# A change to a kernel

A Trainium2 kernel in raw Bass. Each change is traced through the code before it is run; then its result is given, and at the end why.

## The inputs

From the reference program:

~~~python
D_MODEL = 1024
BATCH = 1
SEQ = 1024
DEPTH = 1
CHUNK = 64
D_MIX = D_MODEL
D_CONV = D_MIX // 2
CONV_GROUPS = 8
CONV_WIDTH = 31
HEAD_DIM = 64
N_HEADS = (D_MIX - D_CONV) // HEAD_DIM
N_KV = 2
GROUP = N_HEADS // N_KV
WINDOW = 128
WINDOW_CHUNKS = WINDOW // CHUNK
IN_COLS = 2 * D_CONV + N_HEADS * HEAD_DIM + 2 * N_KV * HEAD_DIM
N_EXPERTS = 32
TOP_K = 4
D_FF = D_MODEL
SWIGLU_LIMIT = 7.0
SWIGLU_ALPHA = 1.702
EXPERT_BLOCK = 128
EPS = 1e-5
kernel_name = "hybrid_conformer_swa_sink_moe_block"
_drawn_inputs = setup_inputs
def setup_inputs(seed: int = 0) -> dict:
    key = jax.random.key(seed)
    ks = jax.random.split(key, 20)
    f32 = jnp.float32
    nrm = lambda k, shape, s: jax.random.normal(k, shape, f32) * s
    return {
        "x": nrm(ks[0], (BATCH, SEQ, D_MODEL), 1.0),
        "norm1_g": 1.0 + nrm(ks[1], (D_MODEL,), 0.02),
        "w_in": nrm(ks[2], (D_MODEL, IN_COLS), D_MODEL ** -0.5),
        "conv_w": nrm(ks[3], (CONV_WIDTH, D_CONV), CONV_WIDTH ** -0.5),
        "conv_b": nrm(ks[4], (D_CONV,), 0.02),
        "conv_ln_g": 1.0 + nrm(ks[5], (D_CONV,), 0.02),
        "conv_ln_b": nrm(ks[6], (D_CONV,), 0.02),
        "q_norm_g": 1.0 + nrm(ks[7], (HEAD_DIM,), 0.02),
        "k_norm_g": 1.0 + nrm(ks[8], (HEAD_DIM,), 0.02),
        "sinks": nrm(ks[9], (N_HEADS,), 1.0),
        "w_out": nrm(ks[10], (D_MIX, D_MODEL), D_MIX ** -0.5),
        "norm2_g": 1.0 + nrm(ks[11], (D_MODEL,), 0.02),
        "router_w": nrm(ks[12], (D_MODEL, N_EXPERTS), D_MODEL ** -0.5),
        "router_b": nrm(ks[13], (N_EXPERTS,), 0.01),
        "w1": nrm(ks[14], (N_EXPERTS, D_MODEL, 2 * D_FF), D_MODEL ** -0.5),
        "b1": nrm(ks[15], (N_EXPERTS, 2 * D_FF), 0.02),
        "w2": nrm(ks[16], (N_EXPERTS, D_FF, D_MODEL), D_FF ** -0.5),
        "b2": nrm(ks[17], (N_EXPERTS, D_MODEL), 0.02),
    }
def setup_inputs(seed=0):
    import zlib
    import numpy as np
    out = dict(_drawn_inputs(seed))
    spreads = {}
    factors = {'q_norm_g': 6.055, 'k_norm_g': 3.577, 'sinks': 4.121, 'b1': 5.498, 'b2': 6.289}
    for name, (base, spread) in spreads.items():
        noise = np.random.default_rng([zlib.crc32(name.encode()), seed]).standard_normal(out[name].shape)
        drawn = base * np.exp(spread * noise) if base else spread * noise
        out[name] = __import__('jax').numpy.asarray(drawn.astype(out[name].dtype))
    for name, factor in factors.items():
        out[name] = (out[name] * factor).astype(out[name].dtype)
    return out
~~~

## The kernel

This version passes the check below. Parts that the changes do not touch are left out, as marked.

~~~python
from contextlib import ExitStack
import numpy as np
import concourse.bass as bass
from concourse import mybir
P = 128
SEQ, D = 1024, 1024
NT = SEQ // P
KD = D // P
D_CONV, WIDTH = 512, 31
CT = D_CONV // P
PAD = WIDTH - 1
HD, NH, NKV = 64, 8, 2
GROUP = NH // NKV
QKV = NH * HD + 2 * NKV * HD
CHUNK = 64
WIN = 3 * CHUNK
NE, TOPK, FF = 32, 4, 1024
MT = FF // P
SLOTS = 256
WIDTHS = [128, 136, 144, 152, 176, 192, 256]
TQ = 64
QMAX = NE + SEQ * TOPK // SLOTS
ROW = D + NE
# ... lines 24 to 29 stand in the diff
    ALU, ACT, AX = mybir.AluOpType, mybir.ActivationFunctionType, mybir.AxisListType
    ds = bass.ds
    x2 = x.rearrange("b s d -> (b s) d")
# ... lines 33 to 36 left out
    with ExitStack() as ctx:
        ctx.enter_context(nc.allow_non_contiguous_dma(reason="small constants"))
        def sb(name, shape, dt=f32):
            return ctx.enter_context(nc.sbuf_tensor(name, shape, dt))
# ... lines 41 to 58 left out
        g1 = part(120, 2, SLOTS)
        sg = part(122, 2, SLOTS)
# ... lines 61 to 72 left out
        qT = part(7.5, GROUP, P)
        S = part(9.5, NH, WIN)
# ... lines 75 to 94 left out
        kT = part(176.5, CHUNK + SEQ)
# ... lines 96 to 101 left out
        ones_f = sb("ones_f", [P, P])
# ... lines 103 to 109 left out
        qcol = sb("qcol", [P, 1])
# ... lines 111 to 139 left out
        rkd = sb("rkd", [P, NT, NE])
        rank = sb("rank", [P, NT, NE])
        cum = sb("cum", [P, 2, 16 + NE])
# ... lines 143 to 157 stand in the diff
        idxf = sb("idxf", [P, 2])
        spots = sb("spots", [P, 2, 4])
        idx_q = sb("idx_q", [P, 8], i32)
        copies = sb("copies", [P, P])
        quad = sb("quad", [P, 4])
        quad_id = sb("quad_id", [P, 1])
        lnv = sb("lnv", [P, 2, NT // 2])
        lnr = sb("lnr", [P, 2, NT // 2])
        b1c = sb("b1c", [P, 2 * MT])
# ... lines 167 to 169 left out
        bank = [ctx.enter_context(nc.psum_tensor(f"bank{b}", [P, HALF], f32)) for b in range(8)]
# ... lines 171 to 176 left out
        b2_in, ident_ready, consts = sem("b2_in"), sem("ident_ready"), sem("consts")
# ... lines 178 to 183 left out
        qt_mm, qt_ev, s_mm, s_ev = sem("qt_mm"), sem("qt_ev"), sem("s_mm"), sem("s_ev")
        m_ready, e_ready, p_ready = sem("m_ready"), sem("e_ready"), sem("p_ready")
        pt_mm, pt_ev, o_mm, o_ev = sem("pt_mm"), sem("pt_ev"), sem("o_mm"), sem("o_ev")
# ... lines 187 to 197 left out
        rank_mm, diag_ready, tab_mm, tab_ready = (sem(n) for n in ("rank_mm", "diag_ready", "tab_mm", "tab_ready"))
        w1_in = [sem(f"w1_in{c}") for c in range(2)]
        w2_in = [sem(f"w2_in{c}") for c in range(2)]
        oh_ready, idx_mm, idx_ready = sem("oh_ready"), sem("idx_mm"), sem("idx_ready")
        gath_in = [sem(f"gath_in{h}") for h in range(2)]
        first_tok_ready = sem("first_tok_ready")
        quad_in, gate_in, g2_in, spots_ready, spread_mm, idx_q_ready = (sem(n) for n in (
            "quad_in", "gate_in", "g2_in", "spots_ready", "spread_mm", "idx_q_ready"))
        xt_mm, xt_ev, cur_ready = sem("xt_mm"), sem("xt_ev"), sem("cur_ready")
        hid_mm, hid_free, g1_ready, sg_ready, sg_free, act_ready = (sem(n) for n in (
            "hid_mm", "hid_free", "g1_ready", "sg_ready", "sg_free", "act_ready"))
        y_mm, yT_ev, yt_mm, yt_ev = sem("y_mm"), sem("yT_ev"), sem("yt_mm"), sem("yt_ev")
        added = [sem(f"added{i}") for i in range(2)]
        pool_past = sem("pool_past")
        dve_own, act_own, pool_own, dve_loop = sem("dve_own"), sem("act_own"), sem("pool_own"), sem("dve_loop")
# ... lines 213 to 236 left out
        def load_b2(sp, e):
            src = b2[e:e + 1, :] if isinstance(e, int) else b2[ds(e, 1), :]
            sp.dma_start(b2_rows, src.to_broadcast([P, D])).then_inc(b2_in, 16)
        @block.sync
        def _(sp):
# ... lines 242 to 262 left out
            for g in range(NKV):
                lo = D_CONV + g * GROUP * HD
                sp.dma_start(w_o[g * HD:(g + 1) * HD, CT:KD, :],
                             w_out[lo:lo + GROUP * HD, :].rearrange("(j p) n -> p j n", p=HD)).then_inc(wo_in, 16)
            sp.wait_ge(conv_done, 2)
            sp.dma_start(g2_row, norm2_g.rearrange("(o n) -> o n", o=1).to_broadcast([P, D])).then_inc(g2_in, 16)
            for t in range(NT):
# ... lines 270 to 272 left out
                if t == 3:
                    sp.wait_ge(pt_ev, 3 * NT)
# ... lines 275 to 286 left out
                sp.wait_ge(gath_in[h], 16)
            for c in range(2):
# ... lines 289 to 295 stand in the diff
                    sp.wait_ge(hid_mm, q * MT + (4 * c + 4 - MT))
                    load_w1(sp, c, e)
# ... lines 298 to 308 left out
        def gather_first(pool):
            pool.wait_ge(idx_ready, 1)
            pool.sem_inc(pool_past, 1)
# ... lines 312 to 315 left out
        def gather_gates(pool):
            for h in range(2):
                pool.indirect_dma_start(out=gsel[:, h, :], out_offset=None, in_=gates_d,
                                        in_offset=bass.IndirectOffsetOnAxis(ap=idx_next[:, h:h + 1], axis=0)
                                        ).then_inc(gate_in, 16)
        def gather_quads(pool, n):
            pool.wait_ge(idx_q_ready, n)
            pool.sem_inc(pool_past, 1)
# ... lines 324 to 327 left out
        def add_rows(pool, h, rows):
            n = rows.shape[0]
            pool.indirect_dma_start(out=out2, out_offset=bass.IndirectOffsetOnAxis(ap=idx_cur[0:n, h:h + 1], axis=0),
                                    in_=rows, in_offset=None, compute_op=ALU.add).then_inc(added[h], 16)
        @block.gpsimd
        def _(pool):
            own = [0]
            def link(ins):
                own[0] += 1
                ins.then_inc(pool_own, 1)
                pool.wait_ge(pool_own, own[0])
# ... lines 339 to 345 left out
            pool.sem_inc(ident_ready, 1)
# ... lines 347 to 367 left out
            pool.sem_inc(consts, 1)
            def glu(i):
                pool.wait_ge(glu_ev, 2 * (i + 1))
                c, h = divmod(i, 2)
                pool.tensor_tensor(zT[:, c, PAD + h * HALF:PAD + (h + 1) * HALF], sigb[:, i % 2, :],
                                   valb[:, i % 2, :], ALU.mult).then_inc(z_ready, 1)
# ... lines 374 to 400 left out
            link(pool.memset(zeros, 0.0))
            for i in range(2):
# ... lines 403 to 414 stand in the diff
                    pool.wait_ge(added[i], q * 16 + 16)
                pool.sem_inc(pool_past, 1)
                add_rows(pool, 0, ytok[:, 0, :])
                with pool.If(over < 1):
# ... lines 419 to 421 left out
            for i in range(2):
                pool.wait_ge(added[i], n_pass * 16 + 16)
            pool.wait_ge(gate_in, n_pass * 32 + 32)
# ... lines 425 to 434 stand in the diff
            def take_y(b):
                a.wait_ge(yt_mm, q2 + b + 1)
                if b == 0:
                    a.wait_ge(cur_ready, q + 1)
                    for i in range(2):
                        a.wait_ge(added[i], q * 16 + 16)
                lo = b * HALF
                a.activation(ytok[:, 0, lo:lo + HALF], bank[4 + b][:], ACT.Copy, scale=gate_cur[:, 0:1])
                a.activation(ytok[:, 1, lo:lo + HALF], bank[7][:], ACT.Copy, scale=gate_cur[:, 1:2]
                             ).then_inc(yt_ev, 1)
            def take_rows(b):
                a.wait_ge(yt_mm, q2 + b + 1)
                a.sem_inc(y_mm, KD // 2)
                if b == 0:
                    a.wait_ge(cur_ready, q + 1)
                    for i in range(2):
                        a.wait_ge(added[i], q * 16 + 16)
                a.activation(ytok[:, 0, b * HALF:(b + 1) * HALF], bank[4 + b][:], ACT.Copy,
# ... lines 453 to 461 stand in the diff
                take_yT(6)
                take_yT(7)
                take_y(1)
        @block.scalar
        def _(a):
            own = [0]
            def link(ins):
                own[0] += 1
                ins.then_inc(act_own, 1)
                a.wait_ge(act_own, own[0])
            def rows(v, n):
                return v.rearrange("(r c) -> r c", r=n)
            small = [(rows_b1, b1.rearrange("e (m c) -> (e m) c", c=P).rearrange("(g r) c -> r g c", r=P)),
                     (rw[:], router_w.rearrange("(k p) e -> p k e", p=P)),
                     (sink[:], rows(sinks, 1).to_broadcast([P, NH])),
                     (rb[:], rows(router_b, 1).to_broadcast([P, NE]))]
# ... lines 478 to 499 left out
            def take_gate(i, src):
                if i >= 2:
                    a.wait_ge(z_ready, i - 1)
                a.activation(sigb[:, i % 2, :], src[:], ACT.Sigmoid).then_inc(glu_ev, 1)
            def take_val(i, src):
                a.activation(valb[:, i % 2, :], src[:], ACT.Copy).then_inc(glu_ev, 1)
            def tap_zero(i):
                c, h = divmod(i, 2)
                a.wait_ge(z_ready, i + 1)
                a.activation(cT[:, c, h * HALF:(h + 1) * HALF], zT[:, c, h * HALF:(h + 1) * HALF], ACT.Identity,
                             scale=col(CW + c * WIDTH), bias=col(CB + c)).then_inc(first_tap, 1)
# ... lines 511 to 526 left out
            def take_qT(s):
                a.wait_ge(qt_mm, s + 1)
                a.activation(qT, bank[6][:].rearrange("p (j q) -> p j q", j=GROUP), ACT.Copy, scale=col(QG))
                a.activation(kT[:, CHUNK + s * P:CHUNK + (s + 1) * P], bank[7][:, 0:P], ACT.Copy, scale=col(KG)
                             ).then_inc(qt_ev, 1)
            def take_scores(s):
                if s == 0:
                    a.wait_ge(s_clear, 1)
# ... lines 535 to 542 stand in the diff
                    a.activation(S[CHUNK:P, 2 * b:2 * b + 2, CHUNK:], src[CHUNK:P, :, CHUNK:], ACT.Copy,
                                 scale=HD ** -0.5).then_inc(s_ev, 1)
            def exps(s):
# ... lines 546 to 552 left out
            def normalize(s):
                a.wait_ge(e_ready, s + 1)
                a.wait_ge(rden_ready, s + 1)
                for h in range(NH):
                    p_ = prob[:, h, CHUNK:]
                    last = a.activation(p_, p_, ACT.Copy, scale=rden[:, h:h + 1])
                last.then_inc(p_ready, 1)
            def take_PT(s):
                for g in range(NKV):
                    a.wait_ge(pt_mm, 3 * s + g + 1)
                    a.activation(PTc[:, g * GROUP:(g + 1) * GROUP, :],
                                 bank[g][:].rearrange("p (j q) -> p j q", j=GROUP), ACT.Copy).then_inc(pt_ev, 1)
                a.wait_ge(pt_mm, 3 * s + 3)
                a.activation(PTp, bank[older_bank(s)][:].rearrange("p (j q) -> p j q", j=NH), ACT.Copy
                             ).then_inc(pt_ev, 1)
            def take_o(s):
                a.wait_ge(o_mm, s + 1)
                a.activation(aT[:, :, s * P:(s + 1) * P], bank[o_bank(s)][:].rearrange("p (j q) -> p j q", j=GROUP), ACT.Copy
                             ).then_inc(o_ev, 1)
# ... lines 572 to 577 left out
            def swish(h):
                for c in range(CT):
                    a.wait_ge(cn_done, CT * h + c + 1)
                    src = cT[:, c, h * HALF:(h + 1) * HALF]
                    a.activation(src, src, ACT.Silu, bias=col(LB + c), scale=col(LG + c)).then_inc(mix_ready, 1)
# ... lines 583 to 663 left out
            for i in range(4):
                a.wait_ge(xt_mm, i + 1)
                for k in (2 * i, 2 * i + 1):
                    last = a.activation(xT[:, k, :], bank[6 + i % 2][:, (k % 2) * SLOTS:(k % 2 + 1) * SLOTS], ACT.Copy)
# ... lines 668 to 674 stand in the diff
        OWN = 32
        def take_codes(v):
            return v.tensor_copy(idf[:], bank[6][:, 0:4])
        def take_idx(v, dst):
            codes = idf[:].rearrange("p (h c) -> p c h", c=2)
            return v.scalar_tensor_tensor(dst, codes[:, 0], float(P), codes[:, 1], ALU.mult, ALU.add)
        def dve_pass(v, q, e, e_next, prep, one_hots):
            q8 = v.snap(q * 8)
            q32 = v.snap(q * OWN)
            own = [0]
            def link(ins):
                own[0] += 1
                ins.then_inc(dve_loop, 1)
                v.wait_ge(dve_loop, q32 + own[0])
            link(v.tensor_copy(b1c[:], b1T[:, ds(e * (2 * MT), 2 * MT)]))
            def hidden_a(m):
                r = m % 2
                if m >= 2:
                    v.wait_ge(act_ready, q8 + (m - 1))
                v.wait_ge(hid_mm, q8 + m + 1)
                v.tensor_scalar(g1[:, r, :], bank[r][:, 0:SLOTS], b1c[:, m:m + 1], LIMIT, ALU.add, ALU.min
                                ).then_inc(g1_ready, 1)
                v.tensor_scalar(l1[:, r, :], bank[r][:, SLOTS:], b1c[:, MT + m:MT + m + 1], LIMIT + 1.0,
                                ALU.add, ALU.min).then_inc(hid_free, 1)
            def hidden_b(m):
                r = m % 2
                v.wait_ge(sg_ready, q8 + m + 1)
                own[0] += 1
                v.tensor_tensor(tt[:, r, :], g1[:, r, :], sg[:, r, :], ALU.mult).then_inc(dve_loop, 1)
                v.wait_ge(dve_loop, q32 + own[0])
# ... lines 705 to 710 stand in the diff
                if m < MT - 1:
# ... lines 712 to 737 stand in the diff
                ins = v.transpose(xT[:, :, g * 32:(g + 1) * 32], gath_q[:, g, :].rearrange("p (k r) -> p k r", k=KD))
                if g % 2 == 1:
                    ins.then_inc(xt_ev, 1)
            v.sem_inc(dve_loop, OWN - own[0])
            v.wait_ge(b2_in, q * 16 + 16)
            for b in range(2):
                v.wait_ge(yt_ev, q * 2 + b + 1)
                for h in range(2):
                    y = ytok[:, h, b * HALF:(b + 1) * HALF]
                    last = v.scalar_tensor_tensor(y, b2_rows[:, b * HALF:(b + 1) * HALF], gate_cur[:, h:h + 1], y,
                                                  ALU.mult, ALU.add)
            last.then_inc(y_ready, 1)
        @block.vector
        def _(v):
            own = [0]
            def link(ins):
                own[0] += 1
                ins.then_inc(dve_own, 1)
                v.wait_ge(dve_own, own[0])
# ... lines 757 to 759 left out
            def norm_x(t):
                v.wait_ge(xrs, t + 1)
                v.tensor_scalar(xin[:, t, :], xin[:, t, :], rs[:, 0, t:t + 1], None, ALU.mult).then_inc(u_ready, 1)
            def take_uT(g):
                h, k = divmod(g, KD)
                v.wait_ge(ut_mm, g + 1)
                v.tensor_scalar(uT[:, k, h * HALF:(h + 1) * HALF], bank[7][:], col(G1 + k), None, ALU.mult
# ... lines 767 to 776 left out
            link(v.tensor_reduce(fold[:], ident[:].rearrange("p (g e) -> p e g", g=4), AX.X, ALU.add))
            v.tensor_copy(copies[:].rearrange("p (q e) -> p q e", q=4), fold[:].unsqueeze(1).to_broadcast([P, 4, NE])
                          ).then_inc(fold_ready, 1)
# ... lines 780 to 785 stand in the diff
            v.wait_ge(b1_mm, 1)
            link(v.tensor_copy(b1T[:], bank[5][:]))
            b1v = b1T[:].rearrange("p (e s) -> p e s", e=NE)
            v.tensor_scalar_add(b1v[:, :, MT:], b1v[:, :, MT:], 1.0).then_inc(b1_done, 1)
# ... lines 790 to 796 left out
            def tap(c, lo, hi, j):
# ... lines 798 to 802 left out
                if c == CT - 1 and j == WIDTH - 1:
                    v.sem_inc(conv_done, 1)
# ... lines 805 to 809 left out
            def norm_qk(s, blocks):
# ... lines 811 to 821 left out
                v.tensor_tensor(qn[:, GROUP], qs[:, HALF:HALF + P].rearrange("p (g d) -> p g d", g=NKV),
                                r[:, NH:10].unsqueeze(2).to_broadcast([P, NKV, HD]), ALU.mult).then_inc(qn_ready, 1)
            def softmax_a(s):
                v.wait_ge(s_ev, 4 * s + 4)
# ... lines 826 to 838 left out
            def deviation(h):
                v.wait_ge(var_mm, h + 1)
                v.tensor_scalar_add(lnv[:, h, :], bank[4][:, 0:NT // 2], EPS).then_inc(lvar, 1)
            def rescale(h):
                v.wait_ge(ln_mm, h + 1)
                v.wait_ge(cen_done, CT * (h + 1))
                for c in range(CT):
                    t_ = cT[:, c, h * HALF:(h + 1) * HALF]
                    v.tensor_tensor(t_, t_, bank[4][:], ALU.mult).then_inc(cn_done, 1)
            some_taps(16, EARLY)
            norm_qk(0, EARLY)
            for s in ATTN:
# ... lines 851 to 860 stand in the diff
                    some_taps(4, blocks)
                if s >= 1:
# ... lines 863 to 874 left out
            def residual(t, sides=(0, 1)):
# ... lines 876 to 878 left out
                for b in sides:
                    v.wait_ge(wo_mm, 2 * t + b + 1)
                    v.tensor_tensor(hb[:, t % 4, b * HALF:(b + 1) * HALF], bank[mixed_bank(t) + b][:],
                                    xh[:, t % 2, b * HALF:(b + 1) * HALF], ALU.add).then_inc(h_ready if b else h_half, 1)
# ... lines 883 to 893 left out
            def route(t):
# ... lines 895 to 911 left out
                v.tensor_scalar(vrow[:, t % 2, D:ROW], gg[:], gs[:, 2:3], None, ALU.mult).then_inc(gate_ready, 1)
# ... lines 913 to 932 left out
            link(v.scalar_tensor_tensor(rka[:, :, 0], tokid[:], nE[:, 0:1], pos_mm[:, :, 0], ALU.add, ALU.subtract))
            link(v.tensor_tensor(rkd[:, :, 0], pos_mm[:, :, 0], rka[:, :, 0], ALU.subtract))
            link(v.tensor_tensor(rkd[:, :, 0], rkd[:, :, 0], Mf[:, :, 0], ALU.mult))
            link(v.tensor_tensor(r8[:], rka[:, :, 0], rkd[:, :, 0], ALU.add))
            def prep(ranks, base):
                return v.tensor_scalar(r8[:], ranks, base, None, ALU.subtract)
            def one_hots():
                for t in range(NT):
                    last = v.tensor_scalar(onehot[:, t, :], iota_s[:], r8[:, t:t + 1], None, ALU.is_equal)
                last.then_inc(oh_ready, 1)
            one_hots()
            v.tensor_copy(pos[:], pos_mm)
# ... lines 945 to 951 stand in the diff
            for i in range(5):
                k = 1 << i
                link(v.tensor_tensor(cum[:, (i + 1) % 2, 16:], cum[:, i % 2, 16:], cum[:, i % 2, 16 - k:16 + NE - k],
                                     ALU.add))
            last_pass = cum[:, 1, 16:]
            link(v.tensor_scalar(tb[:, 0, :], last_pass, qcol[:], None, ALU.is_le))
            link(v.tensor_tensor(tb[:, 1, :], tb[:, 0, :], last_pass, ALU.mult))
            v.tensor_reduce(tc[:, 0:1], tb[:, 0, :], AX.X, ALU.add)
            link(v.tensor_reduce(tc[:, 1:2], tb[:, 1, :], AX.X, ALU.max))
            link(v.tensor_scalar(tb[:, 0, :], iota_e[:], tc[:, 0:1], None, ALU.is_equal))
            link(v.tensor_tensor(tb[:, 1, :], tb[:, 0, :], nE[:], ALU.mult))
            v.tensor_reduce(tc[:, 2:3], tb[:, 1, :], AX.X, ALU.add)
            link(v.tensor_tensor(tc[:, 3:4], qcol[:], tc[:, 1:2], ALU.subtract))
            link(v.tensor_scalar_mul(tc[:, 3:4], tc[:, 3:4], float(SLOTS)))
            link(v.tensor_tensor(tc[:, 4:5], tc[:, 2:3], tc[:, 3:4], ALU.subtract))
            link(v.tensor_scalar(tb[:, 0, 0:len(WIDTHS) - 1], limits[:], tc[:, 4:5], None, ALU.is_lt))
            link(v.tensor_reduce(tc[:, 5:6], tb[:, 0, 0:len(WIDTHS) - 1], AX.X, ALU.add))
# ... lines 969 to 975 stand in the diff
            link(v.tensor_scalar(t1(AT), t1(VALID), -float(TQ), float(TQ), ALU.mult, ALU.add))
            link(v.tensor_tensor(t1(TIER), t1(TIER), t1(AT), ALU.add))
            v.tensor_scalar(diag[:, 0:TQ], of_pass, t1(TIER), None, ALU.mult).then_inc(diag_ready, 1)
            v.wait_ge(tab_mm, 1)
            link(v.tensor_copy(hits, bank[1][:, 0:TQ]))
            link(v.tensor_scalar(circ, hits, hits[:, 0:1], None, ALU.subtract))
            link(v.tensor_scalar(keys, circ, 0.0, float(len(WIDTHS)), ALU.is_lt, ALU.mult))
            link(v.tensor_tensor(circ, circ, keys, ALU.add))
            link(v.scalar_tensor_tensor(keys, circ, float(TQ), iota_q[:], ALU.mult, ALU.add))
            link(v.tensor_tensor(circ, keys, of_pass, ALU.mult))
            link(v.tensor_reduce(t1(OWN_KEY), circ, AX.X, ALU.add))
            link(v.tensor_scalar(circ, keys, t1(OWN_KEY), None, ALU.is_lt))
# ... lines 988 to 1008 stand in the diff
            link(v.tensor_tensor(rka[:], rka[:], nE[:].unsqueeze(1).to_broadcast([P, NT, NE]), ALU.add))
            link(v.tensor_tensor(rkd[:], pos[:], rka[:], ALU.subtract))
            link(v.tensor_tensor(rkd[:], rkd[:], Mf[:], ALU.mult))
            link(v.tensor_tensor(rank[:], rka[:], rkd[:], ALU.add))
# ... lines 1013 to 1019 stand in the diff
                dve_pass(v, q, e, e_next, prep, one_hots)
        def pe_pass(pe, q, n, slots_to_tokens):
            mm = pe.matmul
            q2, q4, q8 = pe.snap(q * 2), pe.snap(q * 4 + 4), pe.snap(q * 8)
            q16, q32 = pe.snap(q * 16 + 16), pe.snap(q * 32 + 32)
            for m in range(MT):
                if m % 4 == 0:
                    pe.wait_ge(w1_in[m // 4], q32)
                pe.wait_ge(hid_free, q8 + m + 1)
                for side in range(2):
                    lo = side * FF + m * P
                    for k in range(KD):
                        if m == 0 and side == 0 and k == 0:
                            pe.wait_ge(xt_ev, q4)
                        last = mm(bank[m % 2][:, side * SLOTS:side * SLOTS + n],
# ... lines 1035 to 1043 stand in the diff
            def down(d, ms):
                if 0 in ms:
                    if d % 4 == 0:
                        pe.wait_ge(w2_in[d // 4], q16)
                    pe.wait_ge(yT_ev, q8 + d + 1)
                for m in ms:
                    if d == 0 or (d == 1 and m == MT - 1):
                        pe.wait_ge(act_ready, q8 + m + 1)
                    last = mm(bank[2 + d % 2][:, 0:n],
                              w2_sb[:, m, d * P:(d + 1) * P], act[:, m, 0:n],
                              start=m == 0, stop=m == MT - 1)
                if MT - 1 in ms:
                    last.then_inc(y_mm, 1)
            def trans_y(d):
                pe.wait_ge(yT_ev, q8 + d + 3)
# ... lines 1059 to 1067 left out
            def down_rows(b, ms):
# ... lines 1069 to 1071 left out
                for m in ms:
                    if b == 0:
                        pe.wait_ge(act_ready, q8 + m + 1)
# ... lines 1075 to 1094 left out
        def _(pe):
            mm = pe.matmul
# ... lines 1097 to 1130 left out
                gated(i, 1, bank[2 * i + 1])
                gated(i, 0, bank[2 * i]).then_inc(glu_mm, 1)
            pe.wait_ge(wcv_in[1], 32)
# ... lines 1134 to 1140 stand in the diff
                gated(unit_of(s), 0, bank[7]).then_inc(val_mm, 1)
            def proj_q(s):
                if s == 0:
# ... lines 1144 to 1147 left out
                for k in range(KD):
                    last = mm(bank[4][:], uT[:, k, s * P:(s + 1) * P], w_qkv[:, k, 0:HALF], start=k == 0,
                              stop=k == KD - 1)
                last.then_inc(q_mm, 1)
            def proj_kv(s):
# ... lines 1153 to 1157 left out
                for k in range(KD):
                    last = mm(bank[5][:, 0:2 * P], uT[:, k, s * P:(s + 1) * P], w_qkv[:, k, HALF:QKV], start=k == 0,
                              stop=k == KD - 1)
                last.then_inc(kv_mm, 1)
            def trans_q(s):
# ... lines 1163 to 1166 left out
                for j in range(GROUP):
# ... lines 1168 to 1170 left out
                pe.transpose(bank[7][:, 0:P], flat[:, GROUP, :], ident[:]).then_inc(qt_mm, 1)
            def scores(s):
# ... lines 1173 to 1188 stand in the diff
                    for j in range(GROUP):
                        last = pe.transpose(bank[g][:, j * P:(j + 1) * P], prob[:, g * GROUP + j, P:2 * P], ident[:])
# ... lines 1191 to 1199 left out
            def weigh_v(s):
                pe.wait_ge(pt_ev, 3 * s + 3)
                for g in range(NKV):
                    o = bank[o_bank(s)][g * HD:(g + 1) * HD, :]
                    last = mm(o, vv[:, s, g * HD:(g + 1) * HD], PTc[:, g * GROUP:(g + 1) * GROUP, :],
# ... lines 1205 to 1210 left out
            def out_half(t, part_, sides=(0, 1), ins=range(CT)):
                if part_ == 0:
                    if t == 0:
                        pe.wait_ge(wo_in, 48)
                        pe.wait_ge(qt_ev, NT)
                        pe.wait_ge(o_ev, 1)
                    if t == 1:
                        pe.wait_ge(s_ev, 4 * NT)
                        pe.wait_ge(o_ev, 2)
                    if t == 2:
                        pe.wait_ge(pt_ev, 3 * NT)
                        pe.wait_ge(o_ev, NT)
                    if t >= 3:
                        pe.wait_ge(h_ready, t - 1)
                for b in sides:
                    for i in ins:
                        src = (aT if part_ == 0 else cT)[:, i, t * P:(t + 1) * P]
                        k = i + (CT if part_ == 0 else 0)
                        last = mm(bank[mixed_bank(t) + b][:], src, w_o[:, k, b * HALF:(b + 1) * HALF],
                                  start=part_ == 0 and i == 0, stop=part_ == 1 and i == CT - 1)
                    if part_ == 1 and CT - 1 in ins:
                        last.then_inc(wo_mm, 1)
            def mean_sum(h, lo, hi):
                if lo == 0:
                    pe.wait_ge(kv_ev, NT)
                    pe.wait_ge(consts, 1)
# ... lines 1237 to 1254 left out
            def spread(h):
                pe.wait_ge(lrs, h + 1)
                for t in range(NT // 2):
                    last = pe.transpose(bank[4][:, t * P:(t + 1) * P], lnr[:, h, t:t + 1].to_broadcast([P, P]), ident[:])
# ... lines 1259 to 1261 left out
            for s in ATTN:
# ... lines 1263 to 1271 left out
                if s + 1 < NT:
                    proj_q(s + 1)
# ... lines 1274 to 1282 stand in the diff
                if unit_of(s) is not None:
                    val_unit(s)
# ... lines 1285 to 1289 left out
            def fold_logits(u):
                pe.wait_ge(lt_ev, u + 1)
                mm(bank[6][:, P:P + NE], lgT[:], fold[:], start=True, stop=True).then_inc(lg_mm, 1)
            def turn_rows(u, sides=(0, 1)):
                if u == 0:
                    pe.wait_ge(cn_done, 2 * CT)
                if u == 1:
                    pe.wait_ge(o_ev, NT)
# ... lines 1298 to 1359 left out
            def slots_to_tokens(n):
# ... lines 1361 to 1365 left out
                last.then_inc(idx_mm, 1)
            slots_to_tokens(1)
            pe.wait_ge(diag_ready, 1)
            mm(bank[1][:, 0:TQ], ones_f[:], diag[:, 0:TQ], start=True, stop=True).then_inc(tab_mm, 1)
# ... lines 1370 to 1377 left out
            for h in range(2):
                pe.wait_ge(first_tok_ready, h + 1)
# ... lines 1380 to 1396 stand in the diff
                        pe_pass(pe, q, n, slots_to_tokens)
# ... lines 1398 to 1407 stand in the diff
def kernel(**inputs):
    import concourse.bacc as bacc
# ... lines 1410 to 1420 left out
~~~

## The check

Each version is built for the chip and then run in the instruction-level simulator with its race detector on. The run must end, and the outputs must be finite and agree with the reference within bounds. A version can fail by a data race, a semaphore race, a deadlock, NaN or inf, wrong values, a read of memory that it has not written, or a refusal by the build. The simulator fills memory that was never written with NaN and refuses most reads of bytes that still belong to an earlier tile.

## Change 1, to the kernel above

~~~diff
--- before.py
+++ after.py
@@ -24,6 +24,7 @@
 LIMIT, ALPHA, EPS = 7.0, 1.702, 1e-5
 NEG = -1.0e30
 HALF = 512
+BANK_PAIRS = ((0, 2), (1, 3))
 def hybrid_block(nc, x, norm1_g, w_in, conv_w, conv_b, conv_ln_g, conv_ln_b, q_norm_g, k_norm_g, sinks,
                  w_out, norm2_g, router_w, router_b, w1, b1, w2, b2, out):
     f32, bf16, i32, u32 = mybir.dt.float32, mybir.dt.bfloat16, mybir.dt.int32, mybir.dt.uint32
@@ -143,15 +144,16 @@
         tb = sb("tb", [P, 3, NE])
         tc = sb("tc", [P, 16])
         limits = sb("limits", [P, len(WIDTHS) - 1])
-        diag = sb("diag", [P, 5 * TQ + 4])
+        diag = sb("diag", [P, 4 * TQ + 4])
         iota_q = sb("iota_q", [P, TQ])
         trow = sb("trow", [P, 3, TQ])
-        tabI = sb("tabI", [P, 4 * TQ + 4], i32)
+        tabI = sb("tabI", [P, 3 * TQ + 4], i32)
         baseB = sb("baseB", [P, 64])
         r8 = sb("r8", [P, NT])
         idf = sb("idf", [P, 4])
         idx_next = sb("idx_next", [P, 2], i32)
         first_rows = sb("first_rows", [2, 2], i32)
+        idx_pass = sb("idx_pass", [P, 2], i32)
         idx_cur = sb("idx_cur", [P, 2], i32)
         gate_cur = sb("gate_cur", [P, 2])
         gsel = sb("gsel", [P, 2, NE])
@@ -289,7 +291,7 @@
                 load_w2(sp, c, 0)
             load_b2(sp, 0)
             sp.wait_ge(tab_ready, 1)
-            n_pass = sp.value_load(tabI[0:1, 4 * TQ:4 * TQ + 1], min_val=NE, max_val=QMAX)
+            n_pass = sp.value_load(tabI[0:1, 3 * TQ:3 * TQ + 1], min_val=NE, max_val=QMAX)
             with sp.Fori(1, n_pass) as q:
                 e = sp.value_load(tabI[0:1, ds(q, 1)], min_val=0, max_val=NE - 1)
                 for c in range(2):
@@ -403,12 +405,13 @@
                 pool.indirect_dma_start(out=out2, out_offset=bass.IndirectOffsetOnAxis(ap=first_rows[:, i:i + 1], axis=0),
                                         in_=zeros, in_offset=None, compute_op=ALU.add).then_inc(added[i], 16)
             pool.wait_ge(tab_ready, 1)
-            n_pass = pool.value_load(tabI[0:1, 4 * TQ:4 * TQ + 1], min_val=NE, max_val=QMAX)
+            n_pass = pool.value_load(tabI[0:1, 3 * TQ:3 * TQ + 1], min_val=NE, max_val=QMAX)
             with pool.Fori(0, n_pass) as q:
                 over = pool.value_load(tabI[0:1, ds(q + TQ, 1)])
-                pool.wait_ge(cur_ready, q + 1)
                 pool.wait_ge(xt_ev, q * 4 + 4)
                 gather_quads(pool, q + 1)
+                pool.wait_ge(cur_ready, q + 1)
+                pool.sem_inc(pool_past, 1)
                 gather_gates(pool)
                 pool.wait_ge(y_ready, q + 1)
                 for i in range(2):
@@ -425,10 +428,11 @@
         def act_pass(a, q, over):
             q8 = a.snap(q * 8)
             q2 = a.snap(q * 2)
-            for m in range(MT):
-                a.wait_ge(g1_ready, q8 + m + 1)
-                a.wait_ge(sg_free, q8 + m + 1)
-                a.activation(sg[:, m % 2, :], g1[:, m % 2, :], ACT.Sigmoid, scale=ALPHA).then_inc(sg_ready, 1)
+            def sigmoids():
+                for m in range(MT):
+                    a.wait_ge(g1_ready, q8 + m + 1)
+                    a.wait_ge(sg_free, q8 + m + 1)
+                    a.activation(sg[:, m % 2, :], g1[:, m % 2, :], ACT.Sigmoid, scale=ALPHA).then_inc(sg_ready, 1)
             def take_yT(d):
                 a.wait_ge(y_mm, q8 + d + 1)
                 a.activation(yT[:, d, :], bank[2 + d % 2][:, 0:SLOTS], ACT.Copy).then_inc(yT_ev, 1)
@@ -453,9 +457,11 @@
                              scale=gate_cur[:, 0:1]).then_inc(yt_ev, 1)
                 a.sem_inc(yT_ev, KD // 2)
             with a.If(over < 1):
+                sigmoids()
                 take_rows(0)
                 take_rows(1)
             with a.Else():
+                sigmoids()
                 for d in range(6):
                     take_yT(d)
                 take_y(0)
@@ -535,8 +541,8 @@
                 else:
                     a.wait_ge(e_ready, s)
                 lo = CHUNK if s == 0 else 0
-                for b in range(4):
-                    a.wait_ge(s_mm, 4 * s + b + 1)
+                for n, b in enumerate(BANK_PAIRS[0] + BANK_PAIRS[1]):
+                    a.wait_ge(s_mm, 4 * s + n + 1)
                     src = bank[b][:, 0:2 * WIN].rearrange("p (h w) -> p h w", h=2)
                     a.activation(S[0:CHUNK, 2 * b:2 * b + 2, lo:2 * CHUNK], src[0:CHUNK, :, lo:2 * CHUNK], ACT.Copy,
                                  scale=HD ** -0.5)
@@ -668,7 +674,7 @@
                 last.then_inc(xt_ev, 1)
             a.sem_inc(yT_ev, 2)
             a.wait_ge(tab_ready, 1)
-            n_pass = a.value_load(tabI[0:1, 4 * TQ:4 * TQ + 1], min_val=NE, max_val=QMAX)
+            n_pass = a.value_load(tabI[0:1, 3 * TQ:3 * TQ + 1], min_val=NE, max_val=QMAX)
             with a.Fori(0, n_pass) as q:
                 over = a.value_load(tabI[0:1, ds(q + 64, 1)])
                 act_pass(a, q, over)
@@ -705,6 +711,8 @@
                 v.sem_inc(sg_free, 1)
                 v.scalar_tensor_tensor(act[:, m, :], l1[:, r, :], 1.0 - LIMIT, tt[:, r, :], ALU.max, ALU.mult
                                        ).then_inc(act_ready, 1)
+            link(prep(rank[:, :, ds(e_next, 1)].rearrange("p t o -> p (t o)"), baseB[:, ds(q + 1, 1)]))
+            one_hots()
             hidden_a(0)
             for m in range(1, MT):
                 hidden_a(m)
@@ -712,26 +720,25 @@
                     hidden_b(m - 1)
                 if m == MT - 2:
                     hidden_b(m)
-                if m == 1:
-                    link(prep(rank[:, :, ds(e_next, 1)].rearrange("p t o -> p (t o)"), baseB[:, ds(q + 1, 1)]))
-                    one_hots()
-                if m == 3:
-                    for i in range(2):
-                        v.wait_ge(added[i], q * 16 + 16)
-                    v.wait_ge(gate_in, q * 32 + 32)
-                    v.tensor_copy(idx_cur[:], idx_next[:])
-                    link(v.tensor_copy(gate_cur[:], gsel[:, :, ds(e, 1)].rearrange("p h o -> p (h o)")))
-                    v.sem_inc(cur_ready, 1)
+                if m == 2:
                     v.wait_ge(idx_mm, q + 2)
                     link(take_codes(v))
                     link(take_idx(v, idxf[:]))
+                    link(v.tensor_copy(idx_pass[:], idx_next[:]))
+                    v.wait_ge(gate_in, q * 32 + 32)
                     v.tensor_copy(idx_next[:], idxf[:]).then_inc(idx_ready, 1)
                     v.tensor_tensor(spots[:], idxf[:].unsqueeze(2).to_broadcast([P, 2, 4]),
                                     quad[:].unsqueeze(1).to_broadcast([P, 2, 4]), ALU.mult).then_inc(spots_ready, 1)
-                if m == 5:
+                if m == 3:
                     v.wait_ge(spread_mm, q + 1)
                     v.tensor_scalar(idx_q[:], bank[6][:, 16:24], 4.0, quad_id[:], ALU.mult, ALU.add
                                     ).then_inc(idx_q_ready, 1)
+                if m == 4:
+                    for i in range(2):
+                        v.wait_ge(added[i], q * 16 + 16)
+                    v.tensor_copy(idx_cur[:], idx_pass[:])
+                    link(v.tensor_copy(gate_cur[:], gsel[:, :, ds(e, 1)].rearrange("p h o -> p (h o)")))
+                    v.sem_inc(cur_ready, 1)
             hidden_b(MT - 1)
             v.wait_ge(quad_in, q * 128 + 128)
             for g in range(8):
@@ -780,6 +787,10 @@
             link(v.tensor_reduce(quad[:], ident[:].rearrange("p (g e) -> p g e", g=4), AX.X, ALU.add))
             link(v.scalar_tensor_tensor(quad_id[:], quad[:, 2:3], 2.0, quad[:, 1:2], ALU.mult, ALU.add))
             link(v.scalar_tensor_tensor(quad_id[:], quad[:, 3:4], 3.0, quad_id[:], ALU.mult, ALU.add))
+            v.memset(cum[:], 0.0)
+            v.memset(diag[:, 4 * TQ:], 0.0)
+            v.wait_ge(consts, 1)
+            link(v.tensor_scalar(tc[:, 10:11], qcol[:], float(TQ), 1000.0, ALU.is_ge, ALU.mult))
             v.wait_ge(small_in, 16 * N_SMALL)
             for k in range(KD):
                 v.tensor_scalar(rw[:, k, :], rw[:, k, :], col(G2 + k), None, ALU.mult)
@@ -851,10 +862,11 @@
                 blocks = min(EARLY + s, UNITS)
                 if s < NT - 1:
                     some_taps(2.5, max(blocks - 1, EARLY))
+                if s == NT - 1:
+                    deviation(0)
                 if s >= 1:
                     softmax_a(s - 1)
                 if s == NT - 1:
-                    deviation(0)
                     some_taps(2, blocks)
                     rescale(0)
                 else:
@@ -945,7 +957,6 @@
             v.wait_ge(idx_mm, 1)
             link(take_codes(v))
             take_idx(v, idx_next[:]).then_inc(idx_ready, 1)
-            link(v.memset(cum[:], 0.0))
             link(v.tensor_scalar(tb[:, 0, :], nE[:], float(SLOTS), 1.0, ALU.is_gt, ALU.add))
             link(v.scalar_tensor_tensor(tb[:, 1, :], nE[:], 2.0 * SLOTS, tb[:, 0, :], ALU.is_gt, ALU.add))
             link(v.scalar_tensor_tensor(cum[:, 0, 16:], nE[:], 3.0 * SLOTS, tb[:, 1, :], ALU.is_gt, ALU.add))
@@ -969,7 +980,7 @@
             link(v.tensor_scalar_min(tc[:, 0:1], tc[:, 0:1], float(NE - 1)))
             of_pass = ident[:, 0:TQ]
             keys, circ, hits = trow[:, 0, :], trow[:, 1, :], trow[:, 2, :]
-            EXPERT, BASE, TIER, VALID, OWN_KEY, AT, RUN, PAST, WRAP = 0, 3, 5, 6, 7, 8, 9, 10, 11
+            EXPERT, BASE, TIER, VALID, OWN_KEY, AT, RUN, PAST, WRAP, PACK = 0, 3, 5, 6, 7, 8, 9, 10, 11, 12
             def t1(c):
                 return tc[:, c:c + 1]
             link(v.tensor_scalar(t1(VALID), qcol[:], last_pass[:, NE - 1:NE], None, ALU.is_lt))
@@ -988,21 +999,20 @@
             link(v.tensor_reduce(t1(AT), circ, AX.X, ALU.add))
             link(v.tensor_scalar(circ, hits, t1(TIER), None, ALU.is_equal))
             link(v.tensor_reduce(t1(RUN), circ, AX.X, ALU.add))
-            link(v.memset(diag[:, 5 * TQ:], 0.0))
-            link(v.tensor_scalar(diag[:, 5 * TQ:5 * TQ + 1], t1(TIER), hits[:, 0:1], None, ALU.is_lt))
-            link(v.scalar_tensor_tensor(t1(WRAP), diag[:, 5 * TQ:5 * TQ + 1], float(len(WIDTHS)), t1(TIER), ALU.mult,
+            link(v.tensor_scalar(diag[:, 4 * TQ:4 * TQ + 1], t1(TIER), hits[:, 0:1], None, ALU.is_lt))
+            link(v.scalar_tensor_tensor(t1(WRAP), diag[:, 4 * TQ:4 * TQ + 1], float(len(WIDTHS)), t1(TIER), ALU.mult,
                                         ALU.add))
-            link(v.tensor_scalar(t1(PAST), qcol[:], float(TQ), 1000.0, ALU.is_ge, ALU.mult))
+            link(v.scalar_tensor_tensor(t1(PACK), t1(WRAP), float(P), t1(RUN), ALU.mult, ALU.add))
             link(v.tensor_tensor(t1(AT), t1(AT), t1(PAST), ALU.add))
             link(v.tensor_scalar(circ, iota_q[:], t1(AT), None, ALU.is_equal))
-            for i, c in enumerate((EXPERT, TIER, RUN, WRAP, BASE)):
+            for i, c in enumerate((EXPERT, TIER, PACK, BASE)):
                 last = v.tensor_scalar(diag[:, i * TQ:(i + 1) * TQ], circ, t1(c), None, ALU.mult)
             last.then_inc(diag_ready, 1)
             v.wait_ge(tab_mm, 2)
-            v.tensor_copy(tabI[:, 0:4 * TQ], bank[1][:, 0:4 * TQ])
-            v.tensor_copy(baseB[:], bank[1][:, 4 * TQ:5 * TQ])
-            v.tensor_scalar(tabI[:, 4 * TQ + 1:4 * TQ + 2], bank[1][:, 5 * TQ:5 * TQ + 1], 0.0, 1.0, ALU.is_gt, ALU.add)
-            v.tensor_copy(tabI[:, 4 * TQ:4 * TQ + 1], last_pass[:, NE - 1:NE]).then_inc(tab_ready, 1)
+            v.tensor_copy(tabI[:, 0:3 * TQ], bank[1][:, 0:3 * TQ])
+            v.tensor_copy(baseB[:], bank[1][:, 3 * TQ:4 * TQ])
+            v.tensor_scalar(tabI[:, 3 * TQ + 1:3 * TQ + 2], bank[1][:, 4 * TQ:4 * TQ + 1], 0.0, 1.0, ALU.is_gt, ALU.add)
+            v.tensor_copy(tabI[:, 3 * TQ:3 * TQ + 1], last_pass[:, NE - 1:NE]).then_inc(tab_ready, 1)
             v.sem_inc(hid_free, 2)
             v.sem_inc(sg_free, 2)
             link(v.tensor_tensor(rka[:], tokid[:].unsqueeze(2).to_broadcast([P, NT, NE]), pos[:], ALU.subtract))
@@ -1013,7 +1023,7 @@
             for i in range(4):
                 v.wait_ge(h_out[i], 16 * (NT // 4))
             v.wait_ge(tab_ready, 1)
-            n_pass = v.value_load(tabI[0:1, 4 * TQ:4 * TQ + 1], min_val=NE, max_val=QMAX)
+            n_pass = v.value_load(tabI[0:1, 3 * TQ:3 * TQ + 1], min_val=NE, max_val=QMAX)
             with v.Fori(0, n_pass) as q:
                 e = v.value_load(tabI[0:1, ds(q, 1)])
                 e_next = v.value_load(tabI[0:1, ds(q + 1, 1)])
@@ -1035,9 +1045,9 @@
                                   w1_sb[:, k, lo:lo + P], xT[:, k, 0:n],
                                   start=k == 0, stop=k == KD - 1)
                 last.then_inc(hid_mm, 1)
-                if m == 2:
+                if m == 1:
                     slots_to_tokens(q + 2)
-                if m == 4:
+                if m == 3:
                     pe.wait_ge(spots_ready, q + 1)
                     mm(bank[6][:, 16:24], copies[:], spots[:].rearrange("p h g -> p (h g)"), start=True,
                        stop=True).then_inc(spread_mm, 1)
@@ -1134,7 +1144,7 @@
             def gate_unit(s):
                 pe.wait_ge(glu_ev, 2 * unit_of(s))
                 if s >= 1:
-                    pe.wait_ge(s_ev, 4 * (s - 1) + 3)
+                    pe.wait_ge(s_ev, 4 * (s - 1) + 2)
                 gated(unit_of(s), 1, bank[2]).then_inc(gate_mm, 1)
             def val_unit(s):
                 pe.wait_ge(qt_ev, s + 1)
@@ -1173,16 +1183,19 @@
                 pe.wait_ge(qt_ev, s + 1)
                 if s == 0:
                     pe.wait_ge(glu_ev, 2 * EARLY + 1)
-                for b in range(4):
-                    if s >= 1 and b < 3:
-                        pe.wait_ge(pt_ev, 3 * (s - 1) + b + 1)
-                    if s >= 1 and b == 3:
-                        pe.wait_ge(o_ev, s)
-                    for h in (2 * b, 2 * b + 1):
-                        g, j = divmod(h, GROUP)
-                        last = mm(bank[b][:, (h % 2) * WIN:(h % 2 + 1) * WIN], qT[g * HD:(g + 1) * HD, j, :],
-                                  kT[g * HD:(g + 1) * HD, s * P:s * P + WIN], start=True, stop=True)
-                    last.then_inc(s_mm, 1)
+                for pair in BANK_PAIRS:
+                    if s >= 1:
+                        if pair == BANK_PAIRS[0]:
+                            pe.wait_ge(pt_ev, 3 * s)
+                        else:
+                            pe.wait_ge(o_ev, s)
+                    for i in range(2):
+                        for b in pair:
+                            g, j = divmod(2 * b + i, GROUP)
+                            last = mm(bank[b][:, i * WIN:(i + 1) * WIN], qT[g * HD:(g + 1) * HD, j, :],
+                                      kT[g * HD:(g + 1) * HD, s * P:s * P + WIN], start=True, stop=True)
+                            if i == 1:
+                                last.then_inc(s_mm, 1)
             def trans_p(s):
                 pe.wait_ge(p_ready, s + 1)
                 for g in range(NKV):
@@ -1274,9 +1287,8 @@
                 if s == NT - 2:
                     mean_sum(0, 0, CT)
                 if s == NT - 1:
-                    out_half(0, 0, (0,))
                     spread(0)
-                    out_half(0, 0, (1,))
+                    out_half(0, 0)
                     mean_sum(1, 0, CT - 1)
                 if s >= 1:
                     trans_p(s - 1)
@@ -1380,17 +1392,17 @@
                 for i in range(2):
                     first_x(i, h)
             pe.wait_ge(diag_ready, 2)
-            mm(bank[1][:, 0:5 * TQ + 4], ones_f[:], diag[:], start=True, stop=True).then_inc(tab_mm, 1)
+            mm(bank[1][:, 0:4 * TQ + 4], ones_f[:], diag[:], start=True, stop=True).then_inc(tab_mm, 1)
             for h in range(2):
                 first_x(2, h)
             pe.wait_ge(tab_ready, 1)
-            n_laps = pe.value_load(tabI[0:1, 4 * TQ + 1:4 * TQ + 2], min_val=1, max_val=2)
+            n_laps = pe.value_load(tabI[0:1, 3 * TQ + 1:3 * TQ + 2], min_val=1, max_val=2)
             for h in range(2):
                 first_x(3, h)
             done = pe.alloc_register("passes_done")
             pe.reg_mov(done, 0)
             with pe.Fori(0, n_laps) as lap:
-                lap8 = pe.snap(lap * len(WIDTHS))
+                lap_base = pe.snap(lap * (len(WIDTHS) * P))
                 def passes(length, n):
                     with pe.Fori(0, length):
                         q = pe.snap(done, min_val=0, max_val=QMAX - 1)
@@ -1398,10 +1410,10 @@
                         pe.reg_add(done, done, 1)
                 for i, n in enumerate(WIDTHS):
                     first = pe.snap(done, min_val=0, max_val=QMAX)
-                    tier = pe.value_load(tabI[0:1, ds(first + 3 * TQ, 1)])
-                    tier = pe.snap(tier - lap8)
-                    with pe.If(tier < i + 1):
-                        length = pe.value_load(tabI[0:1, ds(first + 2 * TQ, 1)], min_val=1, max_val=QMAX)
+                    entry = pe.value_load(tabI[0:1, ds(first + 2 * TQ, 1)])
+                    entry = pe.snap(entry - lap_base)
+                    with pe.If(entry < (i + 1) * P):
+                        length = pe.snap(entry - i * P, min_val=1, max_val=QMAX)
                         passes(length, n)
 _INS = ["x", "norm1_g", "w_in", "conv_w", "conv_b", "conv_ln_g", "conv_ln_b", "q_norm_g", "k_norm_g", "sinks",
         "w_out", "norm2_g", "router_w", "router_b", "w1", "b1", "w2", "b2"]
~~~

### Trace

1. The hunks in order.
- `BANK_PAIRS` is new. `diag` becomes 4*TQ+4 = 260 columns, `tabI` 3*TQ+4 = 196, and `idx_pass` [P,2] i32 is added.
- sp, pool, scalar, vector and PE read `n_pass` (PE the lap count) at 3*TQ (3*TQ+1).
- Pool: `cur_ready` is waited after `gather_quads`, with an extra `pool_past` increment.
- ACT: `sigmoids()` moves inside both branches. `take_scores` drains banks 0,2,1,3.
- DVE pass: prep and one_hots move to the front, index work to m==2, `idx_q` to m==3, `idx_cur`/`gate_cur` to m==4.
- DVE setup: `cum`, the `diag` tail and tc column 10 are written early. `deviation(0)` precedes `softmax_a`.
- Tables: `PACK` (column 12) replaces RUN and WRAP.
- PE: tokens at m==1 and spread at m==3; gate_unit waits one less; scores go by pairs; `spread(0)` goes before `out_half(0, 0)`; tier dispatch uses the packed entry.

2. Table layout. `enumerate((EXPERT, TIER, PACK, BASE))` fills columns 0, 64, 128, 192. Readers: `ds(q, 1)` reads EXPERT, `ds(q + TQ, 1)` reads TIER, `ds(first + 2 * TQ, 1)` reads PACK, and `baseB` copies 192:256. `tabI[:, 0:3*TQ]` takes 0:192, with the pass count at 192 and the laps at 193, from bank column 256. The matmul reads `diag[:]`, 260 columns, under 512 fp32. Columns 0:256 come from the loop, 256 from the `is_lt`, and 257:260 from the early memset. All are written. The rewrite of `diag[:, 0:TQ]` follows `v.wait_ge(tab_mm, 1)`.

3. Is the packing equivalent? PACK = WRAP*128 + RUN. RUN counts equal hits among 64, so it is below 128. `entry < (i + 1) * P` after subtracting lap*896 means WRAP-7*lap <= i, the old test. The new length `entry - i * P` also needs equality.
- Ranks follow keys that are circular from `hits[:, 0:1]`. With first tier 3, lap 0 has WRAP 3..6; at i=0,1,2 the entry is at least 384 and is skipped. At i=3, entry = 384+RUN and the length is RUN. After that run, the next entry has WRAP of at least 4.
- Lap 0, i=6: a wrapped entry is at least 896, not below 896. Lap 1: WRAP 7 gives 896+RUN-896 = RUN at i=0.
- Index n_pass holds an invalid pass, TIER at least 64: 8192-896 = 7296, never below 896. The largest index is 48+128 = 176.
Equality holds wherever the branch is entered, so the snap range 1..48 holds too. The values stay below 9,200, exact in fp32.

4. Early constants. `tc[:, 10:11]` is PAST: (qcol >= 64)*1000, the same formula. Printed code later writes tc columns 0..9, 11 and 12, never 10. It waits `consts`; the Pool lines that write `qcol` before `pool.sem_inc(consts, 1)` are left out, and so are that block's waits. The unlinked memsets of `cum` and `diag` are followed by linked DVE instructions. The skill's PSUM page states that the VectorE queue is strict FIFO, and the later link wait covers them long before the scan. The pads 0:16 of both `cum` halves stay zero because the scan writes only from 16.

5. Scores. Pair (0,2) at i=0 writes heads 0 and 4, at i=1 heads 1 and 5; pair (1,3) writes heads 2,6 and 3,7. Head = 2b+i, at column i*WIN, as the drain expects in `S[..., 2*b:2*b+2]`. Are row tiles mixed in one bank? Banks 0 and 1 take g=0, banks 2 and 3 take g=1, so among the scores matmuls each bank has one row tile; between these matmuls the TensorE collision across row tiles does not arise.
- Increments come in the order 0,2,1,3; ACT's n = 0..3 reads 0,2,1,3. For s=1 the waits are 5,6,7,8, each on its bank's own last matmul.
- Old waits were pt_ev 3s-2, 3s-1, 3s and o_ev s. The new ones are 3s before banks 0,2 and o_ev s before 1,3. Bank 1 was drained at 3s-1, inside 3s, and bank 3 is held by o_ev. The old code already required 3s inside scores(s), so trans_p(s-1) is issued earlier and no cycle appears.
- At s=0, `glu_ev` is waited before all four.

6. gate_unit writes bank 2 after `s_ev` 4(s-1)+2. `then_inc(s_ev, 1)` sits on the last copy of each bank, and bank 2 is second, so +2 is exact. `softmax_a` needs 4s+4 and is order-free. S still has per-bank destinations.

7. `deviation(0)` before `softmax_a(6)`: might var_mm depend on softmax_a(6)? PE has `spread(0)` before trans_p(6) in both versions, so the variance matmul precedes trans_p(6). Whether the squares come from an ACT instruction queued after exps(6) is in left-out lines; a cycle would need that. No printed line shows it. `spread(0)` in bank 4 and `out_half(0, 0)` (which waits `qt_ev` NT) keep their own waits, and both still precede trans_p.

8. DVE pass front. one_hots at q=0 overwrites `onehot` last read by slots_to_tokens(1); `v.wait_ge(idx_mm, 1)` was already met. At q=20, idx_mm 21 was waited at m==2 of pass 19. `r8` is linked. `baseB` q+1 reaches 48, under 64. `rank` is linked before the loop. onehot's placement is left out.

9. Handshake by hand, q=0. PE: m=0, m=1 use hid_free 1,2 (preset 2), then slots_to_tokens(2), fed by oh_ready 2 from the front. DVE: a(0), a(1), b(0), a(2), b(1), then idx_mm 2. PE ran slots_to_tokens before m=2, so it arrives. DVE makes spots_ready 1. PE after m=3 waits for it; DVE's a(3) needs hid_mm 4, issued before that wait. DVE then gets spread_mm 1 and issues idx_q_ready 1. No cycle.
Bank 6: take_codes is linked before spots_ready, so the spread write cannot meet that read. The next tokens matmul uses one-hots that DVE makes after the idx_q read; the wait itself is in left-out lines of slots_to_tokens. At q=0, xt_ev 4 covers ACT's drain of bank 6.

10. Index lifetimes. At m==2 of pass q, `link(v.tensor_copy(idx_pass[:], idx_next[:]))` saves this pass's tokens, then gate_in q*32+32 says the gather that read idx_next has landed (the initial pair gives 32, each pass 32 more), and then idx_next is overwritten. At m==4, added q*16+16 shows the scatter of pass q-1 done, idx_cur takes idx_pass, and gate_cur reads gsel, still this pass's, because Pool regathers only after cur_ready q+1. That new gather reads idx_next, written before the linked gate_cur copy. The last trip ends at gate_in n_pass*32+32, as Pool waits.

11. Could Pool and DVE block each other? Pool in pass q needs xt_ev 4q+4 (end of the preceding pass), idx_q_ready (m==3), cur_ready (m==4). DVE's m==4 needs only adds Pool issued in q-1. quad_in q*128+128 comes from gather_quads, before Pool's cur_ready wait. idx_q is rewritten after the preceding pass's quad_in wait. gate_cur's old readers finished by the yt_ev waits and DVE's final ops. `pool_past` has no printed wait.

12. Link count: b1c, prep, eight hidden_b, codes, idx, idx_pass, gate_cur = 14 printed, below OWN = 32. ACT's sigmoids run once on either branch, before take_rows or take_yT, so sg_ready counts are unchanged and cur_ready at m==4 does not wait on a later ACT step.

13. Weighing. No fault shows in printed lines. Residual risks are the moved `deviation(0)` and the early `consts` wait, both resting on left-out lines. The riskiest new access is the overwrite of `idx_next` at m==2 while old tokens are needed; it is closed by the linked `idx_pass` copy and `v.wait_ge(gate_in, q * 32 + 32)`. The forecast is a pass.

Verdict before the run: it passes the check (chance of passing: 83 in 100).

### Result

The version passed the check. It also gave the right result on a Trainium2 chip.

## Why change 1 passed

A near version failed with a data race:

~~~text
RaceCondition: Single-core race (core 0)
WRITE(idx_next) without proper synchronization with prior op READ(idx_next) that updates gate_in to 16, but this WRITE only waited on gate_in >= 0.
Prior Instruction I-407 :  PL DMACopy out=[dt.float32@gsel_set:[[64, 128], [1, 32]]] in=[dt.float32@token_gates_set:[[32, 1024], [1, 32]], dt.int32@idx_next_set:[[2, 128], [1, 1]], R[Pool_last_index_405]] queue=qPoolDynamic mode=Copy oob_is_err=True cce_op=AluOpType.bypass single_packet=False ant_dge_precooked=False  update:S[gate_in]+=16
[cut]
~~~

From that version to this one:

~~~diff
--- before.py
+++ after.py
@@ -726,4 +726,5 @@
                     link(take_idx(v, idxf[:]))
                     link(v.tensor_copy(idx_pass[:], idx_next[:]))
+                    v.wait_ge(gate_in, q * 32 + 32)
                     v.tensor_copy(idx_next[:], idxf[:]).then_inc(idx_ready, 1)
                     v.tensor_tensor(spots[:], idxf[:].unsqueeze(2).to_broadcast([P, 2, 4]),
@@ -736,5 +737,4 @@
                     for i in range(2):
                         v.wait_ge(added[i], q * 16 + 16)
-                    v.wait_ge(gate_in, q * 32 + 32)
                     v.tensor_copy(idx_cur[:], idx_pass[:])
                     link(v.tensor_copy(gate_cur[:], gsel[:, :, ds(e, 1)].rearrange("p h o -> p (h o)")))
~~~

The easiest place to break is the reuse of `idx_next` in `dve_pass`. The gate gather on the Pool queue reads it as its offset operand, and the change moves its overwrite to `m == 2`, ahead of the `m == 4` block that loads `idx_cur` and `gate_cur`. Two lines keep this right. `link(v.tensor_copy(idx_pass[:], idx_next[:]))` saves the current tokens, and `v.wait_ge(gate_in, q * 32 + 32)` holds the overwrite until both gathers of this pass have completed.

The near version had that wait only at `m == 4`, after the write. Its message names the pair: I-407, the DMACopy that reads `idx_next_set` and raises `gate_in` to 16, against a WRITE of `idx_next` that "only waited on gate_in >= 0". At q = 0 the moved wait asks for 32, two gathers of 16. The two versions differ only in where this wait stands. Pool regathers after `cur_ready` q+1, given at `m == 4`, so the next reads follow the overwrite.

The deciding rule comes from the message: a write over bytes a DMA reads must be ordered after that DMA's read, here by a wait for the increment of that DMA. The DMA skill page supports it, since only the full increment shows that all data landed. The pass on the chip is reported separately.

The trace in hindsight. The forecast was right. Step 10 decided it: it follows `idx_next` through the saved copy and the wait on `gate_in`, with 32 at q = 0, and step 13 names the same overwrite as the riskiest access. The result settles the doubt of step 7 over `deviation(0)` and that of step 4 over the early `consts` wait: neither deadlocks. Steps 4, 7, 8 and 9 lean in part on left-out lines, and step 5 does too, since `o_bank` and `older_bank` are not printed.

To carry over. When the overwrite of an index buffer is moved earlier than the rest of its handover, check that the wait on the semaphore of the indirect DMA reading that buffer moves ahead of the overwrite, and that a saved copy serves later readers.
